# A change to a kernel

A Trainium2 kernel in raw Bass for eight cores. Each change is traced through the code before it is run; then its result is given, and at the end why.

## The inputs

From the reference program:

~~~python
D_MODEL = 1024
BATCH = 8
SEQ = 2048
DEPTH = 1
DEC_BATCH = 128
DEC_SEQ = 8
D_CONF = D_MODEL
CONF_K = 31
D_RNN = 5 * D_MODEL // 4
RNN_BLOCKS = 8
RNN_BLK = D_RNN // RNN_BLOCKS
RNN_K = 4
LRU_C = 8.0
D_FF = 3 * D_MODEL
FFN_K = 3
N_MOD = 6
EPS = 1e-6
IN_SPLITS = [D_CONF, 2 * D_CONF, 2 * D_CONF + D_RNN, 2 * D_CONF + 2 * D_RNN, 2 * D_CONF + 2 * D_RNN + D_MODEL]
D_IN = 2 * D_CONF + 2 * D_RNN + 2 * D_MODEL
def setup_inputs(seed: int = 0) -> dict:
    key = jax.random.key(seed)
    ks = jax.random.split(key, 40)
    f32 = jnp.float32
    nrm = lambda k, shape, scale: jax.random.normal(k, shape, f32) * scale
    L = DEPTH
    u_a = jax.random.uniform(ks[0], (L, D_RNN), f32, 0.9, 0.999)
    s = u_a ** (1.0 / LRU_C)
    lru_lambda = jnp.log(s / (1.0 - s))
    return {
        "x_prompt": nrm(ks[1], (BATCH, SEQ, D_MODEL), 1.0),
        "x_sample": nrm(ks[2], (DEC_BATCH, DEC_SEQ, D_MODEL), 1.0),
        "state_conf_conv": nrm(ks[3], (L, DEC_BATCH, CONF_K - 1, D_CONF), 0.5),
        "state_rnn_conv": nrm(ks[4], (L, DEC_BATCH, RNN_K - 1, D_RNN), 0.5),
        "state_rnn_h": nrm(ks[5], (L, DEC_BATCH, D_RNN), 0.5),
        "state_ffn_conv": nrm(ks[6], (L, DEC_BATCH, FFN_K - 1, 2 * D_FF), 0.5),
        "c_prompt": nrm(ks[7], (BATCH, D_MODEL), 1.0),
        "c_sample": nrm(ks[8], (DEC_BATCH, D_MODEL), 1.0),
        "w_ada": nrm(ks[9], (L, D_MODEL, N_MOD * D_MODEL), 0.5 * D_MODEL ** -0.5),
        "b_ada": nrm(ks[10], (L, N_MOD * D_MODEL), 0.02),
        "g_norm1": 1.0 + nrm(ks[11], (L, D_MODEL), 0.02),
        "w_in": nrm(ks[12], (L, D_MODEL, D_IN), D_MODEL ** -0.5),
        "w_conf_dw": nrm(ks[13], (L, CONF_K, D_CONF), CONF_K ** -0.5),
        "b_conf_dw": nrm(ks[14], (L, D_CONF), 0.02),
        "g_conf_ln": 1.0 + nrm(ks[15], (L, D_CONF), 0.02),
        "b_conf_ln": nrm(ks[16], (L, D_CONF), 0.02),
        "w_conf_out": nrm(ks[17], (L, D_CONF, D_MODEL), D_CONF ** -0.5),
        "w_rnn_conv": nrm(ks[18], (L, RNN_K, D_RNN), RNN_K ** -0.5),
        "b_rnn_conv": nrm(ks[19], (L, D_RNN), 0.02),
        "w_rg": nrm(ks[20], (L, RNN_BLOCKS, RNN_BLK, RNN_BLK), RNN_BLK ** -0.5),
        "b_rg": nrm(ks[21], (L, D_RNN), 0.02),
        "w_ig": nrm(ks[22], (L, RNN_BLOCKS, RNN_BLK, RNN_BLK), RNN_BLK ** -0.5),
        "b_ig": nrm(ks[23], (L, D_RNN), 0.02),
        "lru_lambda": lru_lambda,
        "w_rnn_out": nrm(ks[24], (L, D_RNN, D_MODEL), D_RNN ** -0.5),
        "w_out": nrm(ks[25], (L, D_MODEL, D_MODEL), D_MODEL ** -0.5),
        "g_norm2": 1.0 + nrm(ks[26], (L, D_MODEL), 0.02),
        "w_up": nrm(ks[27], (L, D_MODEL, 2 * D_FF), D_MODEL ** -0.5),
        "w_ffn_dw": nrm(ks[28], (L, FFN_K, 2 * D_FF), FFN_K ** -0.5),
        "b_ffn_dw": nrm(ks[29], (L, 2 * D_FF), 0.02),
        "w_down": nrm(ks[30], (L, D_FF, D_MODEL), D_FF ** -0.5),
        "g_final": 1.0 + nrm(ks[31], (D_MODEL,), 0.02),
    }
~~~

## The kernel

This version passes the check below. Parts that the changes do not touch are left out, as marked.

~~~python
import contextlib
import numpy as np
import concourse.bass as bass
import concourse.mybir as mybir
from concourse.bass_utils import run_bass_kernel_spmd
F32 = mybir.dt.float32
BF16 = mybir.dt.bfloat16
AF = mybir.ActivationFunctionType
ALU = mybir.AluOpType
NCORES = 8
D = 1024
T = 2048
NS = 16
TS = 8
DR = 1280
DFF = 3072
NPASS = 2
EPS = 1e-6
KC = 31
PVO = {}
_o = 0
for _n, _w in [("g1", 8), ("g2", 8), ("gf", 8), ("gln", 8), ("bln", 8),
# ... lines 23 to 26 left out
NPV = _o
STO = {}
# ... lines 29 to 33 left out
NST = _o
def gate_klist():
    out = []
    for j in range(10):
        lo, hi = 128 * j, 128 * j + 127
        g_lo, g_hi = lo // 160, hi // 160
        k_lo, k_hi = (160 * g_lo) // 128, (160 * g_hi + 159) // 128
        out.append(list(range(k_lo, k_hi + 1)))
    return out
KLIST = gate_klist()
PW = (896, 1152)
W = (1024, 1152)
CBASE = (0, 1024)
NCMAX = 1152
class Tile:
    def __init__(self, t, c0, cn, ns):
        self.t, self.c0, self.cn, self.ns = t, c0, cn, ns
        self.pn = cn - ns
    def of(self, buf, ch):
        return buf[:, ch, self.c0:self.c0 + self.cn]
NB = (4 + 112 + NS * 5, 4 + 144)
NV = (128, 144)
NW = (192, 144)
LTILES = ((0, 512), (512, 512)), ((0, 432), (432, 432), (864, 288))
TILES = ([Tile(0, 0, 512, 0), Tile(1, 512, 512, 128)], [Tile(t, 384 * t, 384, 0) for t in range(3)])
def by_phase(ap, n):
    return ap.rearrange("p (q n) -> p n q", n=n)
def by_sample(ap):
    return ap.rearrange("p (s t) -> p s t", t=TS)
class Counts:
    def __init__(self, known=None):
        self.known = known
        self.n = {}
        self.at_ = {}
        self.sems = {}
    def up(self, sem, *key):
        self.n[sem] = self.n.get(sem, 0) + 1
        self.at_[key] = (sem, self.n[sem])
        return 1
    def landed(self, sem, *key):
        self.n[sem] = self.n.get(sem, 0) + 16
        self.at_[key] = (sem, self.n[sem])
        return 16
    def also(self, key, *other):
        self.at_[other] = self.at_[key]
    def at(self, *key):
        if self.known is None:
            return self.sems["none"], 0
        sem, v = self.known[key]
        return self.sems[sem], v
class Gate:
    def __init__(self, e):
        self.e = e
        self.met = {}
    def wait_ge(self, sem, v):
        if v > self.met.get(sem.name, 0):
            self.met[sem.name] = v
            self.e.wait_ge(sem, v)
class Step:
    def __init__(self, kind, p, i=0, t=0):
        self.kind, self.p, self.i, self.t = kind, p, i, t
        self.w, self.ps, self.tb, self.stt = [], {}, {}, []
NWB, PF = 11, 9
NRX = 7
GD = 8
class Plan:
    def __init__(self):
# ... lines 101 to 111 left out
        for t in range(2):
            self.step("xn", 0, 0, t)
        self.sq(0, 1, 0)
        self.stat(0, 1, 0)
        for k in range(8):
            self.ada(8 + k)
            self.ada(k)
            if k > 0:
                self.nrm(0, 1, 0, k - 1)
            if k == 5:
                self.sq(0, 1, 1)
                self.stat(0, 1, 1)
        self.nrm(0, 1, 0, 7)
        for k in range(8):
# ... lines 126 to 128 left out
        self.step("conf in", 0)
        for p in range(NPASS):
            self.mix(p)
            self.ffn(p)
    def step(self, kind, p, i=0, t=0):
        s = Step(kind, p, i, t)
        self.steps.append(s)
        return s
    def slab(self, s, key, kc=8):
        if key not in self.slab_of:
            self.slab_of[key] = len(self.slabs)
            self.slabs.append((key[1:], kc))
        s.w.append(self.slab_of[key])
        self.last_use[self.slab_of[key]] = s
    def bank(self, s, key, n=1):
        s.ps[key] = self.npsum
        self.npsum += n
    def gt(self, s, key=0):
        s.tb[key] = self.ngt
        self.ngt += 1
    def ft(self, s, key=0):
        s.tb[key] = self.nft
        self.nft += 1
    def ht(self, s):
        s.tb[0] = self.nht
        self.nht += 1
    def sq(self, p, w, t):
        s = self.step("sq", p, w, t)
        s.before = self.sq_user
        self.sq_user = ("stat", p, w, t)
    def stat(self, p, w, t):
        s = self.step("stat", p, w, t)
        self.bank(s, 0)
        s.stt = [self.nst]
        self.nst += 1
        self.rstd[p, w, t] = s.stt[0]
    def ada(self, fc):
        s = self.step("ada", 0, fc)
        self.slab(s, (0, "w_ada", fc))
        self.bank(s, 0)
    def nrm(self, p, w, t, ch):
        s = self.step("nrm", p, ch, t)
        s.which = w
        s.stt = [self.rstd[p, w, t]]
        self.gt(s)
    def nrms(self, p, w):
        s = self.step("nrms", p, 0, 1)
        s.which = w
        s.stt = [self.rstd[p, w, 1]]
    def fin(self, p, t):
        for ch in range(8):
            self.step("fin", p, ch, t).stt = [self.rstd[p, 3, t]]
        self.step("store", p, 0, t)
    def proj(self, kind, p, i, key, kc=8):
        s = self.step(kind, p, i)
        self.slab(s, (p,) + key, kc)
        self.bank(s, 0, len(TILES[p]))
        return s
    def rx(self, p, j):
        s = self.proj("rx", p, j, ("w_in", 16 + j))
        self.ht(s)
        self.step("conv4", p, j).tb = s.tb
    def glu(self, p, ch):
        s = self.step("glu", p, ch)
        for n, key in (("g", 8 + ch), ("v", ch)):
            self.slab(s, (p, "w_in", key))
            self.bank(s, n, len(TILES[p]))
        self.ht(s)
    def mx(self, p, ch):
        for half in range(2):
            self.step("mx", p, ch, half)
    def conv(self, p, ch):
        for half in range(2):
            self.bank(self.step("conv", p, ch, half), 0, 2)
    def bounce(self, p, u, v):
        s = self.step("bounce", p)
        s.u, s.v = u, v
    def mga(self, p, f):
        self.proj("mga", p, f, ("w_in", 36 + f))
    def rnn(self, p, j):
        self.proj("rg", p, j, ("w_in", 26 + j))
        s = self.step("gates", p, j)
        for n, w in (("r", "w_rg"), ("i", "w_ig")):
            self.slab(s, (p, w, j), 3)
            self.bank(s, n, len(TILES[p]))
        self.step("sqrt", p, j)
    def lnsq(self, p, t):
        s = self.step("lnsq", p, 0, t)
        s.before = self.sq_user
        self.sq_user = ("ln stat", p, t)
    def lnstat(self, p, t):
        s = self.step("lnstat", p, 0, t)
        self.bank(s, "s")
        self.bank(s, "q")
    def mix(self, p):
        nt = len(TILES[p])
        self.nht = 0
        left = list(range(16, 40)) if p == 0 else []
        def adas(n):
            for _ in range(n):
                if left:
                    self.ada(left.pop(0))
        for j in range(3):
            self.rx(p, j)
            if p > 0 and j < len(TILES[p - 1]):
                self.stat(p - 1, 3, j)
                if j + 1 < len(TILES[p - 1]):
                    self.sq(p - 1, 3, j + 1)
                self.fin(p - 1, j)
            ch = j - (p > 0)
            if 0 <= ch < 2:
                self.step("halo", p, ch)
                self.glu(p, ch)
                self.bounce(p, ch, None)
        self.mx(p, 0)
        for j in range(9):
            if j < 6:
                self.step("halo", p, j + 2)
            self.rnn(p, j)
            if j < 8:
                self.conv(p, j)
            if j < 7:
                self.mx(p, j + 1)
            self.step("scan", p, j)
            if j < 6:
                self.glu(p, j + 2)
            if j < 8:
                self.bounce(p, j + 2 if j < 6 else None, j)
            if j < 7:
                self.rx(p, j + 3)
            if j == 8:
                self.mga(p, 4)
            adas(1)
        self.lnsq(p, 0)
        self.rnn(p, 9)
        self.lnstat(p, 0)
        self.lnsq(p, 1)
        self.mga(p, 5)
        self.lnstat(p, 1)
        self.mga(p, 6)
        if nt == 3:
            self.lnsq(p, 2)
            self.lnstat(p, 2)
        self.step("lnrstd", p)
        self.mga(p, 7)
        self.step("scan", p, 9)
        for ch in range(8):
            self.step("ln", p, ch)
            if ch % 2 == 0:
                self.mga(p, ch // 2)
        self.step("xload", p)
        for f in range(8):
            adas(2)
            self.proj("co", p, f, ("w_co", f))
            s = self.step("yb", p, f)
            self.slab(s, (p, "w_ro", f, 0), 5)
            self.slab(s, (p, "w_ro", f, 1), 5)
            self.slab(s, (p, "w_in", 44 + f))
            self.bank(s, "m", nt)
            self.bank(s, "y", nt)
            for t in range(nt):
                self.gt(s, t)
        for t in range(nt):
            for f in range(8):
                s = self.step("out", p, f, t)
                self.slab(s, (p, "w_out", f))
                self.bank(s, 0)
                if f == 1 and t > 0:
                    self.stat(p, 2, t - 1)
                if f >= 2 and t > 0:
                    self.nrm(p, 2, t - 1, f - 2)
            if t > 0:
                for ch in (6, 7):
                    self.nrm(p, 2, t - 1, ch)
            self.sq(p, 2, t)
    def up(self, p, n, v, t=None):
        s = self.step("up", p, 24 * v + n, t)
        self.slab(s, (p, "w_up", 24 * v + n))
        self.bank(s, 0, len(TILES[p]) if t is None else 1)
        if not t:
            self.ft(s)
            self.first[24 * v + n] = s.tb
        s.tb = self.first[24 * v + n]
        s.sl = 2 * (n % 2) + v
    def taps(self, p, n, v):
        s = self.step("taps", p, 24 * v + n)
        s.tb = self.first[24 * v + n]
        s.sl = 2 * (n % 2) + v
    def mul(self, p, n):
        s = self.step("mul", p, n)
        s.tb = {"g": self.first[n][0], "v": self.first[24 + n][0]}
    def down(self, p, q, f, t=None):
        s = self.step("down", p, f, t)
        s.q = q
        self.slab(s, (p, "w_dn", q, f))
        self.bank(s, 0, len(TILES[p]) if t is None else 1)
    def ffn(self, p):
        nt = len(TILES[p])
        self.nft = 0
        self.first = {}
        for t in range(nt):
            for n in (0, 1):
                for v in (0, 1):
                    self.up(p, n, v, t)
            if t == 0:
                self.stat(p, 2, nt - 1)
                if p == 0:
                    self.nrms(p, 2)
                for ch in range(8):
                    self.nrm(p, 2, nt - 1, ch)
        self.taps(p, 0, 0)
        self.taps(p, 0, 1)
        self.taps(p, 1, 0)
        self.mul(p, 0)
        self.taps(p, 1, 1)
        left = list(range(40, 48)) if p == 0 else []
        for n in range(2, 24):
            self.up(p, n, 0)
            self.taps(p, n, 0)
            self.mul(p, n - 1)
            self.up(p, n, 1)
            self.taps(p, n, 1)
            if left:
                self.ada(left.pop(0))
            if n >= 9:
                self.down(p, (n - 9) // 8, (n - 9) % 8)
            if p + 1 < NPASS and n == 17:
                self.step("xn", p + 1, 0, 0)
            if p + 1 < NPASS and n == 22:
                self.sq(p + 1, 1, 0)
            if p + 1 < NPASS and n == 23:
                self.stat(p + 1, 1, 0)
        self.mul(p, 23)
        self.down(p, 1, 7)
        if p + 1 < NPASS:
            nn = len(TILES[p + 1])
            for t in range(1, nn):
                self.step("xn", p + 1, 0, t)
            for ch in range(8):
                self.nrm(p + 1, 1, 0, ch)
            for f in range(8):
                self.down(p, 2, f)
                if f >= 4 and f - 3 < nn:
                    self.sq(p + 1, 1, f - 3)
                if f >= 5 and f - 4 < nn:
                    self.stat(p + 1, 1, f - 4)
                    for ch in range(8):
                        self.nrm(p + 1, 1, f - 4, ch)
            self.sq(p, 3, 0)
        else:
            for t in range(nt):
                for f in range(8):
                    self.down(p, 2, f, t)
                    if f == 1 and t > 0:
                        self.stat(p, 3, t - 1)
                        self.fin(p, t - 1)
                self.sq(p, 3, t)
            self.stat(p, 3, nt - 1)
            self.fin(p, nt - 1)
class Part:
    def __init__(self, ps, c0, cn, t, sh, s=False):
        self.ps, self.c0, self.cn, self.t, self.sh, self.s = ps, c0, cn, t, sh, s
    def of(self, buf):
        return self.sh(buf[:, self.c0:self.c0 + self.cn])
def build_program(nc, dram, known):
    plan = Plan()
    C = Counts(known)
    top = [16640]
    def alloc(name, shape, dt, at=None):
        nb = int(np.prod(shape[1:])) * (4 if dt == F32 else 2)
        nb = (nb + 63) // 64 * 64
        if at is None:
            at = top[0]
            top[0] += nb
        assert at + nb <= 229376, (name, at + nb)
        ends[name] = at + nb
        return nc.alloc_sbuf_tensor_at(name, list(shape), dt, offset=at).ap()
    ends = {}
    PV = alloc("PV", [128, NPV], F32)
    CNEG = alloc("CNEG", [128, 20], F32)
    HB = alloc("HB", [128, 20], F32)
    HBA = alloc("HBA", [128, 8], F32)
    MSKF = alloc("MSKF", [128, 128], F32)
    CTs = alloc("CTs", [128, 8, 17], F32)
    MSK = alloc("MSK", [128, 128], BF16)
    ONES = alloc("ONES", [128, 128], BF16)
    CTb = alloc("CTb", [128, 8, 17], BF16)
    MOD = alloc("MOD", [128, 48, 17], F32)
    ST = alloc("ST", [128, NST], F32)
    CSN = alloc("CSN", [128, 8, NS * TS], BF16)
    UH = alloc("UH", [128, 8, 32], BF16)
    WT = alloc("WT", [128, 64, 40], BF16)
    RXH = alloc("RXH", [128, 10, 3], BF16)
    UPH = alloc("UPH", [128, 48, 2], BF16)
    HCAR = alloc("HCAR", [128, 10], F32)
    FX = alloc("FX", [128, 16], F32)
    FG = alloc("FG", [128, NS * TS], F32)
    EPSB = alloc("EPSB", [128, 1], F32)
    H = alloc("H", [128, 8, NCMAX], BF16)
    WB = alloc("WB", [128, NWB, 8 * 128], BF16)
    vat = top[0]
    STAT = [alloc("STAT%d" % i, [128, 512], F32) for i in range(4)]
    V8 = [alloc("V8%d" % i, [128, 8, 144], BF16, at=vat + 2304 * i) for i in range(3)]
    gat = top[0]
    GT = [alloc("GT%d" % i, [128, 512], F32) for i in range(4)]
    uat = top[0]
    SQ = alloc("SQ", [128, 8, 512], BF16)
    xat = top[0]
    X = alloc("X", [128, 8, NCMAX], F32)
    yat = top[0]
    YA = alloc("YA", [128, 8, NCMAX], BF16)
    rat = top[0]
    top[0] = xat
    BT = [[alloc("B%s%d" % (n, i), [128, NCMAX], F32) for n in ("R", "I", "A")] for i in range(2)]
    MX = [alloc("MX0", [128, 20, 128], BF16), alloc("MX1", [128, 20, 128], BF16, at=gat)]
    U8 = [alloc("U80", [128, 8, 196], BF16, at=uat), alloc("U81", [128, 8, 196], BF16, at=uat + 3136), alloc("U82", [128, 8, 196], BF16)]
    LT = [alloc("LT%d" % i, [128, NCMAX], F32, at=xat + 6 * 4 * NCMAX + 4 * NCMAX * i) for i in range(2)]
    assert top[0] <= yat and ends["LT1"] <= yat
    top[0] = yat
    FT = [alloc("FT%d" % i, [128, NCMAX], F32) for i in range(4)]
    top[0] = rat
    UC = alloc("UC", [128, 8, 8 * NB[0]], BF16)
    RX = alloc("RX", [128, NRX, 3 + PW[1]], BF16)
# ... lines 452 to 454 left out
    MEAN = alloc("MEAN", [128, NCMAX], F32, at=mat)
    RSTD = alloc("RSTD", [128, NCMAX], F32, at=mat + 4 * NCMAX)
    assert mat + 8 * NCMAX <= rat + 2 * 8 * 8 * NB[0] + NRX * 2 * (3 + PW[1])
    HG = alloc("HG", [128, 10, NCMAX], BF16)
    CSB = alloc("CSB", [128, 8, NS * 32], BF16, at=hat + 6 * 2 * NCMAX)
    top[0] = rat
    GV = alloc("GV", [128, 24, NCMAX], BF16)
    UPB = alloc("UPB", [128, 4, 2 + PW[1]], BF16)
    FS = alloc("FS", [128, 8, NS * TS], F32, at=rat + 20 * 2 * NCMAX)
    XN = [[alloc("XN00", [128, 8, 512], F32, at=yat), alloc("XN01", [128, 8, 512], F32, at=rat)],
          [alloc("XN10", [128, 8, 384], F32, at=rat), alloc("XN11", [128, 8, 384], F32, at=rat + 12288),
           alloc("XN12", [128, 8, 384], F32, at=yat)]]
    PS = nc.alloc_psum_tensor("psb", [128, 8 * 512], F32).ap()
    def pv(name, i, w=1):
        o = PVO[name] + i
        return PV[:, o:o + w]
    def st(name):
        o, w = STO[name]
        return ST[:, o:o + w]
    def ps1(n, cn):
        return PS[:, (n % 8) * 512:(n % 8) * 512 + cn]
    same = lambda a: a
    def runs(p, n0):
# ... lines 478 to 493 left out
        return out
    def cut(p, part):
        if p > 0 or part.c0 + part.cn <= PW[0]:
            return [part]
        n = PW[0] - part.c0
        return [Part(part.ps[:, 0:n], part.c0, n, part.t, same),
                Part(by_sample(part.ps[:, n:n + NS * TS]), PW[0], NS * TS, part.t, by_sample, True)]
    def parts(p, n0):
        return [c for r in runs(p, n0) for c in cut(p, r)]
    def flat(p):
        a = [Part(None, 0, PW[p], len(TILES[p]) - 1, same)]
        if p == 0:
            a.append(Part(None, PW[0], NS * TS, 1, by_sample, True))
        return a
    def one(p, t, n):
        tl = TILES[p][t]
        return Part(ps1(n, tl.cn), tl.c0, tl.cn, t, same)
    def windows(buf2, h, part, j):
        if part.s:
            o = h + PW[0]
            return buf2[:, o:o + NS * (h + TS)].rearrange("p (s w) -> p s w", w=h + TS)[:, :, j:j + TS]
        return part.sh(buf2[:, part.c0 + j:part.c0 + j + part.cn])
    def hist_s(buf2, h, j, n):
        o = h + PW[0]
        return buf2[:, o:o + NS * (h + TS)].rearrange("p (s w) -> p s w", w=h + TS)[:, :, j:j + n]
    def old(p, ch):
        return UC[:, ch, 0:8 * NB[p]].rearrange("p (q n) -> p q n", n=NB[p])[:, :, 0:4]
    def final(p, ch):
        n = PW[p] // 8
        return UC[:, ch, 0:8 * NB[p]].rearrange("p (q n) -> p q n", n=NB[p])[:, :, n:n + 4]
    def samples(ch):
        return UC[:, ch, 0:8 * NB[0]].rearrange("p (q n) -> p q n", n=NB[0])[:, :, 116:196].rearrange("p q (s w) -> p q s w", w=5)
    def mod_s(sec, ch):
        return MOD[:, sec * 8 + ch, 0:16].unsqueeze(2).to_broadcast([128, NS, TS])
    def mod_p(sec, ch):
        return MOD[:, sec * 8 + ch, 16:17]
    def wsrc(m):
        key, kc = plan.slabs[m]
        return dram[key[0]][key[1]] if len(key) == 2 else dram[key[0]][key[1], key[2]]
    def wb(m):
        return WB[:, m % NWB, :].rearrange("p (k f) -> p k f", f=128)
    SEMS = ["none", "consts", "fs_in", "rs_in", "h_in", "cs_in", "wt_in", "cs_old", "cs_new", "st_out", "x_in", "xn_in0", "xn_in1", "xn_in2",
# ... lines 536 to 542 left out
    def pe_program(e):
        g = Gate(e)
        def bank(n):
            if n >= 8:
                g.wait_ge(*C.at("bank free", n - 8))
        def proj(s, sem, name, unit, ks, rhs, ready, ts=None):
            p = s.p
            n = unit
            for tl in (TILES[p] if ts is None else ts):
                bank(n)
                for x, (m, k) in enumerate(ks):
                    g.wait_ge(*C.at("slab in", m))
                    ready(x, tl)
                    mm = e.matmul(ps1(n, tl.cn), lhsT=wb(m)[:, k, :], rhs=rhs(x, tl), start=x == 0, stop=x == len(ks) - 1)
                mm.then_inc(C.sems[sem], C.up(sem, name, p, s.i, tl.t))
                n += 1
            for m, k in ks:
                if plan.last_use[m] is s:
                    C.also((name, p, s.i, tl.t), "slab", m)
        def k8(m):
            return [(m, k) for k in range(8)]
        def h_ready(p, which):
            def ready(k, tl):
                g.wait_ge(*C.at("H", p, which, k, tl.t))
                if tl.ns:
                    g.wait_ge(*C.at("H s", p, which))
            return ready
        h_of = lambda k, tl: tl.of(H, k)
        g.wait_ge(*C.at("ONES"))
        for s in plan.steps:
            p, i, kind = s.p, s.i, s.kind
            if kind == "stat":
                n = s.ps[0]
                tl = TILES[p][s.t]
                bank(n)
                for ch in range(8):
                    g.wait_ge(*C.at("SQ", p, i, s.t, ch))
                    mm = e.matmul(ps1(n, tl.cn), lhsT=ONES, rhs=SQ[:, ch, 0:tl.cn], start=ch == 0, stop=ch == 7)
                mm.then_inc(C.sems["pe_stats"], C.up("pe_stats", "stat", p, i, s.t))
            elif kind == "ada":
                n = s.ps[0]
                m = s.w[0]
# ... lines 585 to 587 left out
                for k in range(8):
                    mm = e.matmul(ps1(n, 17), lhsT=wb(m)[:, k, :], rhs=CTb[:, k, :], start=k == 0, stop=k == 7)
                mm.then_inc(C.sems["pe_mod"], C.up("pe_mod", "ada", i))
                C.also(("ada", i), "slab", m)
            elif kind == "rx":
                proj(s, "pe_rnn", "rx", s.ps[0], k8(s.w[0]), h_of, h_ready(p, 1))
# ... lines 594 to 616 left out
            elif kind == "lnstat":
                c0, cn = LTILES[p][s.t]
                ns, nq = s.ps["s"], s.ps["q"]
                bank(ns)
                bank(nq)
                for ch in range(8):
                    g.wait_ge(*C.at("VC", p, ch))
                    mm = e.matmul(ps1(ns, cn), lhsT=ONES, rhs=UC[:, ch, c0:c0 + cn], start=ch == 0, stop=ch == 7)
                mm.then_inc(C.sems["pe_ln"], C.up("pe_ln", "ln sum", p, s.t))
                for ch in range(8):
                    g.wait_ge(*C.at("ln sq", p, s.t, ch))
                    mm = e.matmul(ps1(nq, cn), lhsT=ONES, rhs=SQ[:, ch, 0:cn], start=ch == 0, stop=ch == 7)
                mm.then_inc(C.sems["pe_ln"], C.up("pe_ln", "ln stat", p, s.t))
            elif kind == "mga":
                proj(s, "pe_merge", "mga", s.ps[0], k8(s.w[0]), h_of, h_ready(p, 1))
            elif kind == "co":
                proj(s, "pe_merge", "co", s.ps[0], k8(s.w[0]), lambda k, tl: tl.of(UC, k), lambda k, tl: g.wait_ge(*C.at("ln", p, k)),
                     [Tile(t, c0, cn, 0) for t, (c0, cn) in enumerate(LTILES[p])])
            elif kind == "yb":
                proj(s, "pe_merge", "mgb", s.ps["m"], k8(s.w[2]), h_of, h_ready(p, 1))
# ... lines 637 to 646 left out
    def act_program(e):
        g = Gate(e)
        def ft(p, n):
            if n >= 4:
                g.wait_ge(*C.at("FT read", p, n - 4))
            return FT[n % 4]
        def ht(p, n):
            if n >= 2:
                g.wait_ge(*C.at("HT read", p, n - 2))
            return FT[n % 2]
        def free(s, key, p, name, t=None):
            for x in range(len(TILES[p]) if t is None else 1):
                C.also(name, "bank free", s.ps[key] + x)
# ... lines 660 to 664 left out
        for s in plan.steps:
            p, i, kind = s.p, s.i, s.kind
            if kind == "sq":
                tl = TILES[p][s.t]
                if s.before is not None:
                    g.wait_ge(*C.at(*s.before))
                for ch in range(8):
# ... lines 672 to 677 left out
                    e.activation(out=SQ[:, ch, 0:tl.cn], in_=src, func=AF.Square).then_inc(C.sems["act_norm"], C.up("act_norm", "SQ", p, i, s.t, ch))
            elif kind == "stat":
                n = s.stt[0]
                cn = TILES[p][s.t].cn
                rs = STAT[n % 4][:, 0:cn]
                g.wait_ge(*C.at("stat", p, i, s.t))
                g.wait_ge(*C.at("eps"))
                if n >= 4:
# ... lines 686 to 690 left out
            elif kind == "nrm":
# ... lines 692 to 694 left out
                g.wait_ge(*C.at("mod", (0 if s.which == 1 else 24) + i))
                e.activation(out=H[:, i, tl.c0:tl.c0 + tl.pn], in_=GT[n % 4][:, 0:tl.pn], func=AF.Identity, bias=mod_p(0 if s.which == 1 else 3, i), scale=1.0).then_inc(
                    C.sems["act_norm"], C.up("act_norm", "GT read", n))
                C.also(("GT read", n), "H", p, s.which, i, s.t)
            elif kind == "ada":
                g.wait_ge(*C.at("ada", i))
                if i // 8 == 2:
                    g.wait_ge(*C.at("HBA"))
# ... lines 703 to 722 left out
            elif kind == "rg":
                if p == 0 and i >= 6:
                    g.wait_ge(*C.at("CSB read"))
                for c in runs(p, s.ps[0]):
# ... lines 727 to 729 left out
            elif kind == "gates":
                TR, TI, TA = BT[i % 2]
# ... lines 732 to 750 left out
            elif kind == "sqrt":
                TR = BT[i % 2][0]
# ... lines 753 to 761 left out
            elif kind == "lnstat":
                c0, cn = LTILES[p][s.t]
                g.wait_ge(*C.at("ln sum", p, s.t))
                g.wait_ge(*C.at("bx", p, 6))
                g.wait_ge(*C.at("RX saved", p, 6))
                e.activation(out=MEAN[:, c0:c0 + cn], in_=ps1(s.ps["s"], cn), func=AF.Identity, scale=1.0 / D).then_inc(
                    C.sems["act_ln"], C.up("act_ln", "bank free", s.ps["s"]))
                C.also(("bank free", s.ps["s"]), "mean", p, s.t)
# ... lines 770 to 815 left out
    def dve_program(e):
        g = Gate(e)
        def gt(n):
            if n >= 4:
                g.wait_ge(*C.at("GT read", n - 4))
            return GT[n % 4]
        fg = []
        def resid(s, sec, src, done):
            p, i = s.p, s.i
            for c in (parts(p, s.ps[0]) if s.t is None else cut(p, one(p, s.t, s.ps[0]))):
# ... lines 826 to 828 left out
                if c.s:
                    tb = by_sample(FG)
                    if fg:
                        g.wait_ge(*C.at(*fg.pop()))
                    e.tensor_tensor(out=tb, in0=c.ps, in1=mod_s(sec, i), op=ALU.mult).then_inc(C.sems["dve_res"], C.up("dve_res", "gated", p, done, i))
                    g.wait_ge(*C.at("gated", p, done, i))
# ... lines 835 to 858 left out
        for s in plan.steps:
            p, i, kind = s.p, s.i, s.kind
            if kind == "ada" and i // 8 in (1, 4):
                g.wait_ge(*C.at("mod", i))
                e.tensor_scalar(out=MOD[:, i, :], in0=MOD[:, i, :], scalar1=1.0, scalar2=pv("g1" if i // 8 == 1 else "g2", i % 8), op0=ALU.add, op1=ALU.mult).then_inc(
                    C.sems["dve_mod"], C.up("dve_mod", "mod scale", i))
            elif kind == "nrm":
# ... lines 866 to 872 left out
                g.wait_ge(*C.at("mod scale", sc * 8 + i))
                if s.which == 1 and p > 0:
                    g.wait_ge(*C.at("up", p - 1, 47, len(TILES[p - 1]) - 1))
                if s.which == 2:
                    g.wait_ge(*C.at("mgb", p, 7, len(TILES[p]) - 1))
                e.scalar_tensor_tensor(out=tb[:, 0:tl.pn], in0=src[:, 0:tl.pn], scalar=mod_p(sc, i), in1=rs[:, 0:tl.pn], op0=ALU.mult, op1=ALU.mult).then_inc(
                    C.sems["dve_norm"], C.up("dve_norm", "scaled", p, s.which, i, s.t))
                if i == 7 and not tl.ns:
                    C.also(("scaled", p, s.which, i, s.t), "STAT read", n)
                    if s.which == 1:
                        C.also(("scaled", p, s.which, i, s.t), "nrm read", p, s.t)
            elif kind == "nrms":
# ... lines 885 to 887 left out
                o = tl.pn
                src = XN[p][1][:, :, o:tl.cn] if s.which == 1 else X[:, :, tl.c0 + o:tl.c0 + tl.cn]
                g.wait_ge(*C.at("rstd", n))
                if s.which == 2:
# ... lines 892 to 901 left out
                g.wait_ge(*C.at("scaled s", p, s.which))
                e.tensor_tensor(out=H[:, :, tl.c0 + o:tl.c0 + tl.cn].rearrange("p c (s t) -> p c s t", t=TS), in0=fs,
                                in1=MOD[:, sh * 8:sh * 8 + 8, 0:16].unsqueeze(3).to_broadcast([128, 8, NS, TS]), op=ALU.add).then_inc(
                    C.sems["dve_norm"], C.up("dve_norm", "H s", p, s.which))
# ... lines 906 to 973 left out
            elif kind == "scan":
                TR, TI, TA = BT[i % 2]
# ... lines 976 to 982 left out
                o, _ = STO["h_s"]
                h0 = ST[:, o + i * 16:o + (i + 1) * 16]
                if p == 0:
                    a0 = by_sample(TA[:, PW[0]:w])[:, :, 0]
                    b0 = by_sample(TI[:, PW[0]:w])[:, :, 0]
                    g.wait_ge(*C.at("h in"))
                    g.wait_ge(*C.at("a", p, i))
                    e.tensor_tensor(out=FX, in0=a0, in1=h0, op=ALU.mult).then_inc(C.sems["dve_rnn"], C.up("dve_rnn", "FX", i))
                    g.wait_ge(*C.at("FX", i))
                    e.tensor_tensor(out=b0, in0=b0, in1=FX, op=ALU.add).then_inc(C.sems["dve_rnn"], C.up("dve_rnn", "b0", i))
# ... lines 993 to 1001 left out
                if p == 0:
                    e.tensor_copy(out=h0, in_=by_sample(TR[:, PW[0]:w])[:, :, TS - 1]).then_inc(C.sems["dve_rnn"], C.up("dve_rnn", "h_s", i))
                    e.tensor_copy(out=HCAR[:, i:i + 1], in_=TR[:, PW[p] - 1:PW[p]]).then_inc(C.sems["dve_rnn"], C.up("dve_rnn", "HCAR", p, i))
                else:
# ... lines 1006 to 1009 left out
            elif kind == "lnsq":
                c0, cn = LTILES[p][s.t]
                g.wait_ge(*C.at(*s.before))
                g.wait_ge(*C.at("conv", p, 7, 1))
                for ch in range(8):
                    g.wait_ge(*C.at("VC", p, ch))
                    e.tensor_tensor(out=SQ[:, ch, 0:cn], in0=UC[:, ch, c0:c0 + cn], in1=UC[:, ch, c0:c0 + cn], op=ALU.mult).then_inc(
                        C.sems["dve_ln"], C.up("dve_ln", "ln sq", p, s.t, ch))
            elif kind == "lnstat":
                c0, cn = LTILES[p][s.t]
                mean, var = MEAN[:, c0:c0 + cn], RSTD[:, c0:c0 + cn]
                g.wait_ge(*C.at("mean", p, s.t))
                e.tensor_tensor(out=var, in0=mean, in1=mean, op=ALU.mult).then_inc(C.sems["dve_ln"], C.up("dve_ln", "mean sq", p, s.t))
                g.wait_ge(*C.at("mean sq", p, s.t))
                g.wait_ge(*C.at("ln stat", p, s.t))
                n = s.ps["q"]
                e.scalar_tensor_tensor(out=var, in0=ps1(n, cn), scalar=1.0 / D, in1=var, op0=ALU.mult, op1=ALU.subtract).then_inc(
# ... lines 1027 to 1041 left out
            elif kind == "co":
                g.wait_ge(*C.at("gate a", p, i))
                for t, (c0, cn) in enumerate(LTILES[p]):
                    ya = YA[:, i, 0:W[p]].rearrange("p (n q) -> p q n", q=8)[:, c0 // NV[p]:(c0 + cn) // NV[p], :]
                    g.wait_ge(*C.at("co", p, i, t))
                    e.scalar_tensor_tensor(out=ya, in0=ya, scalar=1.0, in1=ps1(s.ps[0] + t, cn).rearrange("p (q n) -> p q n", n=NV[p]), op0=ALU.add, op1=ALU.mult).then_inc(
# ... lines 1048 to 1083 left out
            elif kind == "down":
                for x in (range(len(TILES[p])) if s.t is None else [s.t]):
                    g.wait_ge(*C.at("X%d" % s.q if s.q else "X", p, i, x))
                resid(s, 5, "down%d" % s.q, "X%d" % (s.q + 1))
            elif kind == "fin":
                tl = TILES[p][s.t]
                n = s.stt[0]
# ... lines 1091 to 1095 left out
    def pool_program(e):
        g = Gate(e)
        sent = [0]
        def loads(s):
            for m0 in s.w:
                while sent[0] < min(len(plan.slabs), m0 + PF):
                    m = sent[0]
                    sent[0] += 1
                    kc = plan.slabs[m][1]
                    if m >= NWB:
                        g.wait_ge(*C.at("slab", m - NWB))
                    e.dma_start(out=WB[:, m % NWB, 0:kc * 128], in_=wsrc(m)).then_inc(
                        C.sems["w_in%d" % (m % NWB)], C.landed("w_in%d" % (m % NWB), "slab in", m))
        for name, t in (("pv", PV), ("msk", MSKF), ("cT", CTs)):
            e.dma_start(out=t, in_=dram[name]).then_inc(C.sems["consts"], C.landed("consts", "consts in"))
        e.memset(ONES, 1.0).then_inc(C.sems["pool_pre"], C.up("pool_pre", "ONES"))
        e.memset(HCAR, 0.0).then_inc(C.sems["pool_pre"], C.up("pool_pre", "zero"))
        e.memset(EPSB, EPS).then_inc(C.sems["pool_pre"], C.up("pool_pre", "eps"))
        for s in plan.steps:
            p, i, kind = s.p, s.i, s.kind
            last = p == NPASS - 1
            loads(s)
            if kind == "conf in":
                e.dma_start(out=CSB, in_=dram["cs_in"]).then_inc(C.sems["cs_in"], C.landed("cs_in", "CSB"))
                e.dma_start(out=WT, in_=dram["wt"]).then_inc(C.sems["wt_in"], C.landed("wt_in", "WT"))
            elif kind == "halo":
                if p == 0:
# ... lines 1123 to 1128 left out
                else:
# ... lines 1130 to 1133 left out
                    e.tensor_copy(out=old(p, i), in_=UH[:, i, :].rearrange("p (q n) -> p q n", n=4)).then_inc(C.sems["pool_conf"], C.up("pool_conf", "UC halo", p, i))
            elif kind == "bounce" and s.u is not None:
                i = s.u
                g.wait_ge(*C.at("UC", p, i))
# ... lines 1138 to 1142 left out
                else:
                    o, _ = STO["conf_p"]
                    e.tensor_scalar(out=ST[:, o + i * 32:o + (i + 1) * 32].rearrange("p (q n) -> p q n", n=4), in0=final(p, i), scalar1=0.5, scalar2=None,
                                    op0=ALU.mult).then_inc(C.sems["pool_conf"], C.up("pool_conf", "conf saved", p, i))
                if p == 0 and i == 7:
                    g.wait_ge(*C.at("conf new", 7))
                    e.dma_start(out=dram["cs_new"], in_=CSN).then_inc(C.sems["cs_new"], C.landed("cs_new", "cs new"))
            elif kind == "glu":
                f = FT[s.tb[0] % 2]
                g.wait_ge(*C.at("glu", p, i))
                for c in flat(p):
                    fb = f[:, c.c0:c.c0 + c.cn].rearrange("p (n q) -> p n q", q=8)
                    u = by_phase(UC[:, i, 0:8 * NB[p]], NB[p])
                    if c.s:
# ... lines 1157 to 1179 left out
            elif kind == "conv4":
# ... lines 1181 to 1189 left out
                else:
                    o, _ = STO["rconv_p"]
                    e.tensor_copy(out=ST[:, o + i * 3:o + (i + 1) * 3], in_=RX[:, j, PW[p]:PW[p] + 3]).then_inc(C.sems["pool_rnn"], C.up("pool_rnn", "RX saved", p, i))
            elif kind == "up" and not s.t:
                n = i % 24
                o, _ = STO["ffn_s"]
# ... lines 1196 to 1222 left out
        for j in range(10):
            g.wait_ge(*C.at("h_s", j))
            g.wait_ge(*C.at("h_p", j))
            g.wait_ge(*C.at("RX saved", NPASS - 1, j))
            g.wait_ge(*C.at("RX saved s", 0, j))
        for ch in range(8):
            g.wait_ge(*C.at("conf saved", NPASS - 1, ch))
        for c in range(48):
            g.wait_ge(*C.at("UPB saved", NPASS - 1, c))
            g.wait_ge(*C.at("UPB saved s", 0, c))
        e.dma_start(out=dram["st"], in_=ST).then_inc(C.sems["st_out"], C.landed("st_out", "st out"))
        g.wait_ge(*C.at("cs new"))
        g.wait_ge(*C.at("st out"))
    def sp_program(e):
        g = Gate(e)
        for s in plan.steps:
            p, i, kind = s.p, s.i, s.kind
            if kind == "xn":
                tl = TILES[p][s.t]
                if p > 0 and s.t == 0:
                    g.wait_ge(*C.at("down0", p - 1, 7, len(TILES[p - 1]) - 1))
                if p > 0 and s.t == 1:
                    g.wait_ge(*C.at("GV", p - 1, 23))
                    g.wait_ge(*C.at("down1", p - 1, 7, len(TILES[p - 1]) - 1))
                c0 = CBASE[p] + tl.c0
                e.dma_start(out=XN[p][s.t], in_=dram["xT"][:, :, c0:c0 + tl.cn]).then_inc(
                    C.sems["xn_in%d" % s.t], C.landed("xn_in%d" % s.t, "XN", p, s.t))
            elif kind == "states":
                g.wait_ge(*C.at("ada", 7))
                for name, key in (("rs_in", "rconv_s"), ("h_in", "h_s"), ("fs_in", "ffn_s")):
                    e.dma_start(out=st(key), in_=dram[name]).then_inc(C.sems[name], C.landed(name, name[:-3] + " in"))
                e.dma_start(out=dram["cs_old"], in_=dram["cs_in"]).then_inc(C.sems["cs_old"], C.landed("cs_old", "cs old"))
            elif kind == "bounce":
                nb, nv = NB[p], NV[p]
                if s.u is not None:
                    g.wait_ge(*C.at("UC", p, s.u))
                    g.wait_ge(*C.at("UC halo", p, s.u))
                    e.dma_start(out=dram["u%d" % p][s.u].rearrange("g (c q) n -> (g c) (q n)", q=8), in_=UC[:, s.u, 0:8 * nb]).then_inc(
                        C.sems["u_out"], C.landed("u_out", "U out", p, s.u))
                if s.v is not None:
                    g.wait_ge(*C.at("V8", p, s.v, 1))
                    e.dma_start(out=dram["v%d" % p][s.v].rearrange("g c n -> c g n"), in_=V8[s.v % 3][:, :, 0:nv]).then_inc(
                        C.sems["v_out"], C.landed("v_out", "V out", p, s.v))
                if s.u is not None:
                    if s.u >= 3:
                        g.wait_ge(*C.at("conv", p, s.u - 3, 1))
                    else:
                        g.wait_ge(*C.at("stat", 0, 1, 1) if p == 0 else C.at("stat", p - 1, 3, len(TILES[p - 1]) - 1))
                        if p > 0:
                            for t in range(len(TILES[p - 1])):
                                g.wait_ge(*C.at("y out", p - 1, t))
                    g.wait_ge(*C.at("U out", p, s.u))
                    e.dma_start(out=U8[s.u % 3][:, :, 0:nb], in_=dram["u%d" % p][s.u].rearrange("g c n -> c g n")).then_inc(
                        C.sems["u_in"], C.landed("u_in", "U8", p, s.u))
                if s.v is not None:
                    g.wait_ge(*C.at("conf saved", p, s.v))
                    g.wait_ge(*C.at("V out", p, s.v))
                    e.dma_start(out=UC[:, s.v, 0:8 * nv], in_=dram["v%d" % p][s.v].rearrange("g (c q) n -> (g c) (q n)", q=8)).then_inc(
                        C.sems["v_in"], C.landed("v_in", "VC", p, s.v))
            elif kind == "xload":
                g.wait_ge(*C.at("HG", p, 9))
                g.wait_ge(*C.at("conv", p, 7, 1))
                g.wait_ge(*C.at("ln", p, 7))
                e.dma_start(out=X[:, :, 0:W[p]], in_=dram["xT"][:, :, CBASE[p]:CBASE[p] + W[p]]).then_inc(C.sems["x_in"], C.landed("x_in", "X in", p))
            elif kind == "store":
                tl = TILES[p][s.t]
                c0 = CBASE[p] + tl.c0
                g.wait_ge(*C.at("y", p, 7, s.t))
                e.dma_start(out=dram["yT"][:, :, c0:c0 + tl.cn], in_=X[:, :, tl.c0:tl.c0 + tl.cn]).then_inc(
                    C.sems["y_out%d" % s.t], C.landed("y_out%d" % s.t, "y out", p, s.t))
        for t in range(3):
            g.wait_ge(*C.at("y out", NPASS - 1, t))
        g.wait_ge(*C.at("cs old"))
    with contextlib.ExitStack() as stack:
        for name in SEMS:
            C.sems[name] = stack.enter_context(nc.semaphore(name))
        with nc.Block() as block:
            @block.tensor
            def _(e):
                pe_program(e)
            @block.scalar
            def _(e):
                act_program(e)
            @block.vector
            def _(e):
                dve_program(e)
            @block.gpsimd
            def _(e):
                pool_program(e)
            @block.sync
            def _(e):
                sp_program(e)
    return C.at_
def make_nc():
    nc = bass.Bass("TRN2", target_bir_lowering=False)
    dram = {}
    def din(name, shape):
        dram[name] = nc.dram_tensor(name, list(shape), F32, kind="ExternalInput").ap()
    din("xT", [128, 8, T + NS * TS])
    din("cT", [128, 8, 17])
    din("cs_in", [128, 8, NS * 32])
    din("wt", [128, 64, 40])
    din("rs_in", [128, 10 * NS * 3])
    din("h_in", [128, 10 * NS])
    din("fs_in", [128, 48 * NS * 2])
    din("pv", [128, NPV])
    din("msk", [128, 128])
    din("w_ada", [48, 128, 8 * 128])
    din("w_in", [52, 128, 8 * 128])
    din("w_co", [8, 128, 8 * 128])
    din("w_rg", [10, 128, 3 * 128])
    din("w_ig", [10, 128, 3 * 128])
    din("w_ro", [8, 2, 128, 5 * 128])
    din("w_out", [8, 128, 8 * 128])
    din("w_up", [48, 128, 8 * 128])
    din("w_dn", [3, 8, 128, 8 * 128])
    dram["yT"] = nc.dram_tensor("yT", [128, 8, T + NS * TS], F32, kind="ExternalOutput").ap()
    dram["st"] = nc.dram_tensor("st", [128, NST], F32, kind="ExternalOutput").ap()
    for i in range(NPASS):
        dram["u%d" % i] = nc.dram_tensor("u%d" % i, [8, 8, 128, NB[i]], BF16).ap()
        dram["v%d" % i] = nc.dram_tensor("v%d" % i, [8, 8, 128, NV[i]], BF16).ap()
    dram["cs_old"] = nc.dram_tensor("cs_old", [128, 8, NS * 32], F32, kind="ExternalOutput").ap()
    dram["cs_new"] = nc.dram_tensor("cs_new", [128, 8, NS * TS], F32, kind="ExternalOutput").ap()
    return nc, dram
_CACHE = {}
def get_nc():
    if "nc" not in _CACHE:
        nc, dram = make_nc()
        known = build_program(nc, dram, None)
        nc, dram = make_nc()
        build_program(nc, dram, known)
        _CACHE["nc"] = nc
    return _CACHE["nc"]
def fm(a, nch):
    a = np.asarray(a)
    lead = a.shape[:-1]
    a = a.reshape(lead + (nch, 128))
    nd = a.ndim
    perm = (nd - 1, nd - 2) + tuple(range(nd - 2))
    return np.ascontiguousarray(a.transpose(perm))
def slab(w, kc):
    K, Fd = w.shape
    a = w.reshape(kc, 128, Fd // 128, 128).transpose(2, 1, 0, 3)
    return np.ascontiguousarray(a).reshape(Fd // 128, 128, kc * 128)
def kernel(x_prompt, x_sample, state_conf_conv, state_rnn_conv, state_rnn_h, state_ffn_conv,
# ... lines 1368 to 1371 left out
    A = lambda v: np.asarray(v, dtype=f32)
    x_prompt, x_sample = A(x_prompt), A(x_sample)
    pvv = np.zeros((128, NPV), f32)
    def put(name, arr):
        w = arr.reshape(128, -1).shape[1]
        pvv[:, PVO[name]:PVO[name] + w] = arr.reshape(128, -1)
# ... lines 1378 to 1401 left out
    def gate_slab(wg):
        full = np.zeros((DR, DR), f32)
        for g in range(8):
            full[g * 160:(g + 1) * 160, g * 160:(g + 1) * 160] = wg[g]
        out = np.zeros((10, 128, 3, 128), f32)
        for j in range(10):
            for t, k in enumerate(KLIST[j]):
                out[j, :, t, :] = full[k * 128:(k + 1) * 128, j * 128:(j + 1) * 128]
        return out.reshape(10, 128, 3 * 128)
# ... lines 1411 to 1432 left out
    nc = get_nc()
    res = run_bass_kernel_spmd(nc, in_maps, core_ids=list(range(NCORES)))
    y_p = np.zeros((8, T, D), f32)
    y_s = np.zeros((128, TS, D), f32)
# ... lines 1437 to 1440 left out
    def unfm(a):
        nd = a.ndim
        perm = tuple(range(2, nd)) + (1, 0)
        b = a.transpose(perm)
        return b.reshape(b.shape[:-2] + (b.shape[-2] * 128,))
    for i in range(NCORES):
        r = res.results[i]
        yT = np.asarray(r["yT"]).reshape(128, 8, T + NS * TS)
        y_p[i] = unfm(np.concatenate([yT[:, :, 0:PW[0]], yT[:, :, W[0]:]], axis=2))
        y_s[NS * i:NS * (i + 1)] = unfm(yT[:, :, PW[0]:W[0]]).reshape(NS, TS, D)
        stv = np.asarray(r["st"]).reshape(128, NST)
        sec = lambda n, shp: stv[:, STO[n][0]:STO[n][0] + STO[n][1]].reshape((128,) + shp)
# ... lines 1453 to 1465 left out
~~~

## The check

Each version is built for the chip and then run in the instruction-level simulator with its race detector on. The run must end, and the outputs must be finite and agree with the reference within bounds. A version can fail by a data race, a semaphore race, a deadlock, NaN or inf, wrong values, a read of memory that it has not written, or a refusal by the build. The simulator fills memory that was never written with NaN and refuses most reads of bytes that still belong to an earlier tile.

## Change 1, to the kernel above

~~~diff
--- before.py
+++ after.py
@@ -178,6 +178,8 @@
     def fin(self, p, t):
         for ch in range(8):
             self.step("fin", p, ch, t).stt = [self.rstd[p, 3, t]]
+            if p == NPASS - 1 and t == len(TILES[p]) - 1 and ch % 2 == 1 and ch < 7:
+                self.step("store part", p, ch, t)
         self.step("store", p, 0, t)
     def proj(self, kind, p, i, key, kc=8):
         s = self.step(kind, p, i)
@@ -230,11 +232,11 @@
                     self.ada(left.pop(0))
         for j in range(3):
             self.rx(p, j)
-            if p > 0 and j < len(TILES[p - 1]):
-                self.stat(p - 1, 3, j)
-                if j + 1 < len(TILES[p - 1]):
-                    self.sq(p - 1, 3, j + 1)
-                self.fin(p - 1, j)
+            if p > 0 and 1 <= j <= len(TILES[p - 1]):
+                self.stat(p - 1, 3, j - 1)
+                if j < len(TILES[p - 1]):
+                    self.sq(p - 1, 3, j)
+                self.fin(p - 1, j - 1)
             ch = j - (p > 0)
             if 0 <= ch < 2:
                 self.step("halo", p, ch)
@@ -334,6 +336,8 @@
                 self.stat(p, 2, nt - 1)
                 if p == 0:
                     self.nrms(p, 2)
+                    for fc in range(40, 48):
+                        self.ada(fc)
                 for ch in range(8):
                     self.nrm(p, 2, nt - 1, ch)
         self.taps(p, 0, 0)
@@ -341,15 +345,12 @@
         self.taps(p, 1, 0)
         self.mul(p, 0)
         self.taps(p, 1, 1)
-        left = list(range(40, 48)) if p == 0 else []
         for n in range(2, 24):
             self.up(p, n, 0)
             self.taps(p, n, 0)
             self.mul(p, n - 1)
             self.up(p, n, 1)
             self.taps(p, n, 1)
-            if left:
-                self.ada(left.pop(0))
             if n >= 9:
                 self.down(p, (n - 9) // 8, (n - 9) % 8)
             if p + 1 < NPASS and n == 17:
@@ -1284,11 +1285,18 @@
                 g.wait_ge(*C.at("conv", p, 7, 1))
                 g.wait_ge(*C.at("ln", p, 7))
                 e.dma_start(out=X[:, :, 0:W[p]], in_=dram["xT"][:, :, CBASE[p]:CBASE[p] + W[p]]).then_inc(C.sems["x_in"], C.landed("x_in", "X in", p))
+            elif kind == "store part":
+                tl = TILES[p][s.t]
+                c0 = CBASE[p] + tl.c0
+                g.wait_ge(*C.at("y", p, i, s.t))
+                e.dma_start(out=dram["yT"][:, i - 1:i + 1, c0:c0 + tl.cn], in_=X[:, i - 1:i + 1, tl.c0:tl.c0 + tl.cn]).then_inc(
+                    C.sems["y_out%d" % s.t], C.landed("y_out%d" % s.t, "y out part", p, i, s.t))
             elif kind == "store":
                 tl = TILES[p][s.t]
                 c0 = CBASE[p] + tl.c0
+                h0 = 6 if p == NPASS - 1 and s.t == len(TILES[p]) - 1 else 0
                 g.wait_ge(*C.at("y", p, 7, s.t))
-                e.dma_start(out=dram["yT"][:, :, c0:c0 + tl.cn], in_=X[:, :, tl.c0:tl.c0 + tl.cn]).then_inc(
+                e.dma_start(out=dram["yT"][:, h0:8, c0:c0 + tl.cn], in_=X[:, h0:8, tl.c0:tl.c0 + tl.cn]).then_inc(
                     C.sems["y_out%d" % s.t], C.landed("y_out%d" % s.t, "y out", p, s.t))
         for t in range(3):
             g.wait_ge(*C.at("y out", NPASS - 1, t))
~~~

### Trace

1. The diff, hunk by hunk.
 - `fin`: for pass 1 and tile 2, adds "store part" steps after ch 1, 3 and 5.
 - `mix`: the previous pass's `stat`, `sq` and `fin` move from trip j to trip j+1; touches the SP, PE, ACT and DVE step order, SQ, X, STAT and one PSUM bank number per stat.
 - `ffn` first loop: eight `ada(40..47)` steps are placed at t == 0, between `nrms` and the `nrm` steps; touches the slab ring WB, one PSUM bank each, MOD section 5.
 - `ffn` main loop: the old one-per-n `ada` is removed.
 - `sp_program`: a "store part" DMA of two channels on y_out2, and `store` starts at channel 6 for that tile.

2. Store parts first. For pass 1, `len(TILES[1])` is 3, so t = 2. Parts cover channels 0:2, 2:4 and 4:6 and the last store 6:8, so all eight are written once. Each part waits `C.at("y", p, i, s.t)`. The line that increments "y" sits in the left-out lines, but the key is one that the old store already used with i = 7. Both DMA sides are [128, 2, 384] or the like, fp32, issued from SP, which is legal.

3. Can a wait on y_out2 be met by the wrong increments? Pass 0 has tiles 0 and 1 only, so y_out2 is used by the three parts and the last store: 16, 32, 48, 64. "y out part" is never waited for. The closing loop waits `("y out", 1, 2)`, which is 64, the full total of all four DMAs. The Trainium skill states that only the full increment means that all data landed, and 64 can be reached only when all four have finished. This closes.

4. Next the moved `ada` steps and the slab ring. `slab` numbers a slab at first use, so the order in pass 0's `ffn` is fixed by the new plan. Let U be the slab of `up(0, 0, 0, 0)`. At t = 0 the four `up` steps take U (w_up 0), U+1 (w_up 24), U+2 (w_up 1) and U+3 (w_up 25). Then `stat` and `nrms` take none, and `ada(40)` to `ada(47)` take U+4 to U+11.

5. When is slab U released? `slab` sets `self.last_use[self.slab_of[key]] = s` at every use. `up(0, 0, 0, 1)` uses the same key (0, "w_up", 0), so the last use of U is the t = 1 step. In `proj` the release is recorded only under `if plan.last_use[m] is s`. The PE branch for `up` is in the left-out lines, but the only releasing rule printed for a multi-use slab is that one, and the t = 1 matmuls read the slab in any case. So U is free only after PE runs `up(0, 0, 0, 1)`, which comes after all eight `ada` steps.

6. When does Pool fill slot U mod 11 again? `loads` has `if m >= NWB: g.wait_ge(*C.at("slab", m - NWB))`, with NWB = 11. Slab U+11 needs slab U released.
 - Pool at the step with U: sends up to U+8.
 - With U+2: sends up to U+10, needing U-1, which an earlier step released.
 - With U+3: the bound is U+12, so it reaches U+11 and waits for slab U.
Pool's queue stops there.

7. Does PE get past `ada(47)` without U+11? `ada(40)` to `ada(46)` use U+4 to U+10, which Pool has issued. `ada(47)` reads `wb(m)` with m = U+11. Its wait for "slab in" would be among the left-out lines 585 to 587; the `proj` path shows the same wait in print. With that wait PE stands at `ada(47)`, Pool waits for slab U, and slab U waits for PE's `up(0, 0, 0, 1)`, later in PE's program. A cycle between PE and Pool closes in pass 0. In the old plan the next new slab after U+3 was needed only after the t = 1 steps, so the release of U was never behind it.

8. Could the cycle be broken by the order of numbering? `last_use` would have to be the t = 0 step, and the loop `for t in range(nt)` with nt = 2 overwrites it. `kc` and keys differ for w_ada, so no slab is shared. Nothing breaks it.

9. The `mix` hunk, independently. `TILES[0]` has 2 tiles, so in p = 1: j = 0 gives no fin; j = 1 gives stat 0, sq 1 and fin 0 with store(0, t=0); j = 2 gives stat 1 and fin 1 with store(0, t=1). The glu channel is `ch = j - (p > 0)`, so at j = 1 `bounce(1, 0, None)` is appended, ahead of the store of t = 1.

10. What does SP wait for in that bounce? With s.u = 0 < 3 and p > 0: `for t in range(len(TILES[p - 1])): g.wait_ge(*C.at("y out", p - 1, t))`. For t = 1 this is y_out1 >= 16. Only the "store" branch of SP raises y_out1, and store(0, t=1) is the first. It lies after the bounce in SP's own program. SP therefore waits for a DMA that it has not yet issued. Before the change, fin(0, 1) ran at j = 1 ahead of the bounce, so the store preceded the wait.

11. The same bounce also waits for stat (0, 3, 1), which PE runs at j = 2. PE would need nothing printed from SP's stuck queue to get there, but the y_out1 wait alone suffices: SP can never reach its store.

12. Other places, briefly. MOD section 5 is first read by `resid` in `down`, after n = 9, so writing it earlier loses no order. The moved `ada` banks are numbered in plan order and freed in the same order, so the bank ring alone does not add a cycle.

13. Forecast. Two cycles were found: PE and Pool over slab U+11 in pass 0's `ffn`, partly resting on an unseen wait, and SP on its own later store in pass 1, printed in full and certain on every schedule. Neither depends on timing, and the first is met before any output of pass 0's tail. The version is expected to stop with its engines waiting for ever.

Verdict before the run: it deadlocks (chance of passing: 2 in 100).

### Result

The version deadlocked.

~~~text
DeadlockException: Deadlock detected!
simulate(): machine quiescent with 5 timeline(s) still parked — deadlock:
  Core 0: PE waits for PL, PL waits for PE.
  Core 0: PE is stuck at I-2708 (EventSemaphore, just before kernel.py:590): w_in1 (Sem155) is 224 and must be >= 240. PL I-13535 (DMACopy, kernel.py:1108) would add 16, but comes 1 instruction after I-13534, where PL is stuck; 22 more instructions would add to it.
  Core 0: PL is stuck at I-13534 (EventSemaphore, just before kernel.py:1108): pe_up (Sem124) is 4 and must be >= 5. PE I-2734 (Matmult, kernel.py:557) would add 1, but comes 26 instructions after I-2708, where PE is stuck; 235 more instructions would add to it.
  Core 0: DVE is stuck at I-11414 (EventSemaphore, just before kernel.py:879): act_norm (Sem127) is 64 and must be >= 65. ACT I-9422 (Activation, kernel.py:697) would add 1, but comes 3 instructions after I-9419, where ACT is stuck; 165 more instructions would add to it.
  Core 0: SP is stuck at I-14761 (EventSemaphore, just before kernel.py:1249): pe_down (Sem125) is 0 and must be >= 16. PE I-3071 (Matmult, kernel.py:557) would add 1, but comes 363 instructions after I-2708, where PE is stuck; 119 more instructions would add to it.
  Core 0: ACT is stuck at I-9419 (EventSemaphore, just before kernel.py:707): pe_mod (Sem118) is 47 and must be >= 48. PE I-2716 (Matmult, kernel.py:590) would add 1, but comes 8 instructions after I-2708, where PE is stuck.
~~~

## Trying a fix

Steps 5 to 7 found this fault: w_in1 at 224 below 240 is slab U+11 for ada(47), and pe_up at 4 below 5 is up(0, 0, 0, 1). Step 10's SP cycle, still hidden behind it, is mended too.

~~~diff
--- before.py
+++ after.py
@@ -238,9 +238,12 @@
                     self.sq(p - 1, 3, j)
                 self.fin(p - 1, j - 1)
+            if p > 0 and j == len(TILES[p - 1]):
+                self.bounce(p, 0, None)
             ch = j - (p > 0)
             if 0 <= ch < 2:
                 self.step("halo", p, ch)
                 self.glu(p, ch)
-                self.bounce(p, ch, None)
+                if p == 0 or ch > 0:
+                    self.bounce(p, ch, None)
         self.mx(p, 0)
         for j in range(9):
@@ -337,8 +340,10 @@
                 if p == 0:
                     self.nrms(p, 2)
-                    for fc in range(40, 48):
+                    for fc in range(40, 47):
                         self.ada(fc)
                 for ch in range(8):
                     self.nrm(p, 2, nt - 1, ch)
+        if p == 0:
+            self.ada(47)
         self.taps(p, 0, 0)
         self.taps(p, 0, 1)
~~~

Four up slabs and seven ada slabs fill exactly NWB = 11 slots, so PE reaches up(0, 0, 0, 1) without U+11; ada(47) follows the releases. In pass 1 both stores now precede bounce(1, 0) on SP. The main risk is a left-out wait or shared buffer that relied on fin(0, 1) coming before glu(1, 0). The printed buffers of glu do not overlap X, so passing is likely. Chance of passing: 83 in 100.

The patched version passed the check.

The pass confirms that seven `ada` steps before the t = 1 `up` steps fit the ring and that the patched order completes. The bounce move was not tested alone, so the run does not prove it needed. The patch cures both cycles; it gives up only `ada(47)` in the early block and the early place of `bounce(1, 0)`, now after `fin(0, 1)`. The patched version was not run on a chip.

## Why change 1 failed

The deciding rule is in the code: a slot is refilled only after its old slab's last use. Before the change, the first new slab after the four `up` slabs came behind the t = 1 steps. A second rule covers SP: a queue must issue a DMA before it waits for it; `fin(0, 1)` ahead of the bounce kept that. A chip would hang too: the Trainium skill's page on debugging hangs lists an unsatisfiable set of semaphore waits as a cause.

The trace in hindsight. The forecast was right. Steps 4 to 7 decided it. Step 8 is false in one particular: `kc` does not differ, since `ada` and `up` both take the default `kc=8` of `slab`; the keys alone differ, and that is enough for its conclusion that no slab is shared. Step 12 puts the first read of MOD section 5 "after n = 9"; under `if n >= 9` the first `down` is in trip n = 9 itself, and the step's conclusion holds all the same. Steps 5 and 7 rested on left-out PE lines (the `up` branch and the `ada` slab wait); the message settles both.

The second fault, of steps 9 to 11, stands in the printed code, but the first run stopped before reaching it, so it was never seen in a message. The patched version does not have it: `bounce(1, 0)` is appended at j = 2, after `fin(0, 1)`.

To carry over. When slab-using steps are inserted between the first and last use of earlier slabs in a ring, count the slabs from the oldest one still held: a new slab that lands `NWB` places later waits for a use that is still to come on the same engine. When a store moves later in a queue, look for a wait on it in that same queue.
